# A change to a kernel

A Trainium2 kernel in raw Bass. Each change is traced through the code before it is run; then its result is given, and at the end why.

## The inputs

From the reference program:

~~~python
D_MODEL = 1024
BATCH = 1
SEQ = 512
DEPTH = 1
SB_HEADS = 8
SB_HEAD_DIM = 64
SB_WIDTH = SB_HEADS * SB_HEAD_DIM
SB_BLOCK = 128
GLA_HEADS = 4
GLA_DK = 64
GLA_DV = 128
GLA_KW = GLA_HEADS * GLA_DK
GLA_VW = GLA_HEADS * GLA_DV
GLA_RANK = 16
GLA_TAU = 16.0
GLA_CHUNK = 64
D_FF = 2816
CONV_WIDTH = 3
EPS = 1e-6
IN_SIZES = (SB_WIDTH, SB_WIDTH, SB_WIDTH,
            GLA_KW, GLA_KW, GLA_VW, GLA_VW,
            GLA_RANK,
            D_MODEL, D_MODEL)
IN_TOTAL = sum(IN_SIZES)
DEPTH_2 = 2
N_MIXERS = 2
N_A_LAYERS = (DEPTH_2 + 1) // 2
N_B_LAYERS = DEPTH_2 // 2
CHUNK = 128
GATE_WIDTH = D_MODEL
GATE_GROUPS = 8
GATE_GROUP_DIM = GATE_WIDTH // GATE_GROUPS
WINDOW_DILATIONS = ((128, 1), (512, 4), (2048, 16))
N_DIL_GROUPS = len(WINDOW_DILATIONS)
ATT_HEADS = 8
HEAD_DIM = 64
ATT_WIDTH = ATT_HEADS * HEAD_DIM
N_BUCKETS = 32
MAX_EXACT = N_BUCKETS // 2
REL_MAX_DISTANCE = max(w for w, _ in WINDOW_DILATIONS)
D_FF_2 = 4 * D_MODEL
NEG_INF = -1e30
def setup_inputs(seed=0):
    out = dict(first_inputs(seed))
    for name, value in second_inputs(seed + 1).items():
        if name != "x":
            out[name + "_2"] = value
    return out
def setup_inputs(seed=0):
    import zlib
    import numpy as np
    out = dict(_drawn_inputs(seed))
    spreads = {}
    factors = {'b_gate': 8.0,
     'b_alpha': 2.968,
     'gla_norm_g': 6.777,
     'norm_ffn_g': 3.176,
     'conv_b': 8.0,
     'a_ln_g_2': 2.889,
     'a_ln_b_2': 7.053}
    for name, (base, spread) in spreads.items():
        noise = np.random.default_rng([zlib.crc32(name.encode()), seed]).standard_normal(out[name].shape)
        drawn = base * np.exp(spread * noise) if base else spread * noise
        out[name] = __import__('jax').numpy.asarray(drawn.astype(out[name].dtype))
    for name, factor in factors.items():
        out[name] = (out[name] * factor).astype(out[name].dtype)
    return out
~~~

## The kernel

This version passes the check below. Parts that the changes do not touch are left out, as marked.

~~~python
import math
from contextlib import ExitStack
import numpy as np
import concourse.bass as bass
from concourse import mybir
F32 = mybir.dt.float32
F32R = mybir.dt.float32r
ALU = mybir.AluOpType
ACT = mybir.ActivationFunctionType
AX = mybir.AxisListType.X
P = 128
T = 512
D = 1024
# ... lines 14 to 23 left out
VG = 128
GCH = 64
# ... lines 26 to 31 left out
GLA_PLAN = [("q", 0), ("k", 0), ("decay", 0), ("va", 0), ("cumulate", 0), ("vb", 0), ("scale", 0), ("gate", 0), ("gate", 1),
            ("turn", 0), ("gate", 2), ("states", 0), ("q", 1), ("k", 1), ("decay", 1), ("cumulate", 1), ("outputs", 0), ("va", 1),
            ("scale", 1), ("vb", 1), ("norms", 0),
            ("gate", 3), ("turn", 1), ("gate", 4), ("states", 1), ("gate", 5), ("normed", 0), ("outputs", 1),
# ... lines 36 to 133 left out
HEAD_ROWS = slice(0, 64), slice(64, 128)
# ... lines 135 to 140 left out
        self.eng, self.sem, self.n, self.i, self.step = eng, sem, 0, None, 0
# ... lines 142 to 152 left out
def build(nc, wst, xT, prm, cst, wup, wsT, bs, rb, onehot, fdram, out):
    es = ExitStack()
    with es:
        def sb(name, shape, dt=F32, st=es):
            return st.enter_context(nc.sbuf_tensor(name, shape, dt))
        def sem(name):
            return es.enter_context(nc.semaphore(name))
# ... lines 160 to 178 left out
        eps, eps2, rtok, rtk = few[:, 0:1], few[:, 1:2], few[:, 4:8], few[:, 8:16]
        PS = es.enter_context(nc.psum_tensor("ps", [P, 8 * T], F32))
        def bank(b, n=1):
            return PS[:, b * T:(b + n) * T]
        with ExitStack() as m1:
            o_gla = sb("o_gla", [P, 4, T], F32, m1)
# ... lines 185 to 187 left out
            with ExitStack() as m:
# ... lines 189 to 195 left out
                gqk = sb("gqk", [P, 4, T], F32R, m)
                gtok = sb("gtok", [P, 6, T], F32R, m)
                gatr = sb("gatr", [P, 4, T], F32R, m)
                gstr = sb("gstr", [P, 2, 8, P], F32R, m)
                grm = sb("grm", [P, 4, T], F32, m)
# ... lines 201 to 285 left out
        def half_cols(half):
            return slice(half * T // 2, (half + 1) * T // 2)
# ... lines 288 to 301 left out
        def sum_halves():
            both = bank(6)[:, 0:2 * P].rearrange("p (x h d) -> p x h d", x=2, h=2)
            return both[:, :, 0, :], both[:, :, 1, :]
# ... lines 305 to 314 left out
            return tile[:, 0, k, :], tile[:, 1, k, :]
        s_raw = [sem("raw0_loaded"), sem("raw1_loaded")]
        s_hi = sem("unit_hi_done")
        s_split = sem("unit_split_done")
        s_unit = sem("unit_multiplied")
        s_par = sem("params_loaded")
        s_h0 = [sem(f"h{m}_loaded") for m in range(KD)]
        s_pin = sem("decay_inputs_loaded")
        s_con = sem("constants_made")
        s_wz = sem("warm_up_zeroed")
        s_cst = sem("constants_loaded")
        s_free = sem("acc_bank_free")
        s_xhi = sem("x_hi_done")
        s_x = sem("x_split_done")
        s_sqd = sem("square_done")
        s_ss = sem("square_summed")
        s_ssp = sem("square_sums_split")
        s_nmm = sem("mean_square_multiplied")
        s_nsq = sem("rms_done")
        s_rb = sem("inverse_rms_done")
        s_rbb = sem("inverse_rms_spread")
        s_r = sem("operand_split_done")
        s_dch = sem("vector_chain")
        s_ach = sem("scalar_chain")
        s_pch = sem("pool_chain")
        s_gat = sem("gla_scores_copied")
# ... lines 341 to 346 stand in the diff
        s_srs = sem("sb_restarts_made")
        s_gpe = sem("gla_multiplied")
        s_gdv = sem("gla_vector_done")
        s_gac = sem("gla_scalar_done")
        s_gpo = sem("gla_masked")
        s_sqk = sem("sb_qk_split")
        s_spe = sem("sb_multiplied")
        s_svs = sem("sb_values_split")
        s_sbk = sem("sb_stick_and_keep_done")
        s_sgs = sem("sb_gate_sigmoid_done")
        s_spo = sem("sb_masked")
        s_swt = sem("sb_weights_done")
        s_swh = sem("sb_weights_hi_done")
        s_swl = sem("sb_weights_split")
        s_swp = sem("sb_output_halves_swapped")
        s_sob = sem("sb_output_copied")
        s_sig = sem("gate_sigmoid_done")
        s_cv = sem("conv_done")
        s_ge = sem("gelu_done")
        s_gns = sem("gain_products_done")
        s_gnc = sem("gain_roots_done")
        s_cts = sem("token_sums_multiplied")
        s_ctr = sem("token_rms_done")
        s_ctk = sem("token_inverse_rms_done")
        s_csp = sem("token_inverse_rms_spread")
        s_h2 = sem("first_block_normed")
# ... lines 373 to 388 left out
        s_fst = sem("bias_rows_stored")
        s_bld = sem("bias_loaded")
        s_bmm = sem("bias_rows_multiplied")
        s_bdv = sem("bias_rows_copied")
        s_dqk = sem("dilated_qk_split")
        s_dtv = sem("dilated_v_transposed")
        s_dvs = sem("dilated_v_split")
        s_dlo = sem("dilated_logits_multiplied")
        s_dof = sem("dilated_outputs_copied")
        s_min = sem("dilated_maxima_compared")
        s_mex = sem("merge_factors_done")
        s_fac = sem("first_merge_factors_ready")
        s_pmr = sem("first_pairs_merged")
        s_mrg = sem("dilated_merged")
        s_dop = sem("dilated_projection_part")
        s_otr = sem("dilated_outputs_transposed")
        s_dtr = sem("dilated_transposed")
        s_dpv = sem("dilated_values_multiplied")
        s_dad = sem("dilated_bias_added")
        s_dlg = sem("dilated_logits_done")
        s_dco = sem("dilated_outputs_half_copied")
        s_dac = sem("dilated_exp_done")
        s_dhi = sem("dilated_probs_hi_done")
        s_dsp = sem("dilated_probs_split")
        s_perm = sem("dilated_rows_permuted")
        s_out = sem("out_stored")
# ... lines 415 to 420 stand in the diff
            pe.matmul(o, w[0], x[0], start=first, stop=False, **kw)
            pe.matmul(o, w[1], x[0], start=False, stop=False, **kw)
            return pe.matmul(o, w[0], x[1], start=False, stop=done, **kw)
        def mm3_heads(pe, heads, first, done=()):
            for i, (a, b) in enumerate(((0, 0), (1, 0), (0, 1))):
                for x, (o, w, v) in enumerate(heads):
                    ins = pe.matmul(o, w[a], v[b], start=first and i == 0, stop=i == 2, skip_group_check=True)
                    if i == 2 and done:
                        ins.then_inc(done[0], 1)
        @block.sync
        def _(sp):
            for m in range(KD):
                if m < 2:
                    sp.dma_start(raw[:, m, :], wst[m]).then_inc(s_raw[m], 16)
                sp.dma_start(h[:, m, :], xT[m]).then_inc(s_h0[m], 16)
            sp.wait_ge(s_split, 1)
            sp.dma_start(raw[:, 0, :], wst[2]).then_inc(s_raw[0], 16)
            sp.dma_start(con[:, :, :], cst[:, 0:2 * P].rearrange("p (a b) -> p a b", a=2)).then_inc(s_cst, 16)
            sp.dma_start(wu[:, :], wup).then_inc(s_pin, 16)
            sp.dma_start(smask[:, :], cst[:, 2 * P:2 * P + T]).then_inc(s_pin, 16)
            with sp.Fori(0, (NU - 3) // 2, 1) as i:
                for j in range(2):
                    n = 3 + j
                    sp.wait_ge(s_split, at(n - 1, i, 2))
                    sp.dma_start(raw[:, n % 2, :], wst[2 * i + n]).then_inc(s_raw[n % 2], 16)
            for half in range(2):
# ... lines 447 to 452 left out
        def _(pe):
# ... lines 454 to 462 left out
            def dense(u, a, groups, xs, i=None, us=0, as_=0, tick=None, banks=(0, 1), free=False):
                flat = [(g, t) for g, ts in enumerate(groups) for t in ts]
                for n, (g, (j, t, k)) in enumerate(flat):
# ... lines 466 to 471 left out
                    ins = mm3(pe, bank(banks[(a + g) % len(banks)]), w_tile((u + j) % SLOTS, t), xs(k), first, end)
# ... lines 473 to 483 left out
            def two_units(u, a, xs, early, own=None):
                for ks in (range(early), range(early, UT)):
                    for j in range(2):
# ... lines 487 to 490 left out
                        for k in ks:
                            ins = mm3(pe, bank(own[j] if own else (a + j) % 2), w_tile((u + j) % SLOTS, k), xs(k), k == 0, k == UT - 1)
                        if ks[-1] == UT - 1:
                            ins.then_inc(s_unit, 1)
            def loop(name, turns, nu, groups, xs, made, count, before=None, done=0, early=0, own=None):
# ... lines 496 to 504 left out
                else:
                    dense(u, a, groups[:1], fresh(xs, made, count))
                    if before:
                        norm(before)
# ... lines 509 to 515 left out
            def over_partitions(o, hi_, lo_):
                pe.matmul(o, onesr[:, :], hi_, start=True, stop=False)
                return pe.matmul(o, onesr[:, :], lo_, start=False, stop=True)
            def norm(name):
                pe.wait_ge(s_ssp, N0[name])
                over_partitions(bank(7), ssr[:, 0, :], ssr[:, 1, :]).then_inc(s_nmm, 1)
# ... lines 522 to 524 left out
            for k, j in [(k, j) for k in range(KD) for j in range(2)]:
# ... lines 526 to 529 left out
                ins = mm3(pe, bank(j), w_tile(j, k), x_tile(k), k == 0, k == KD - 1)
# ... lines 531 to 541 left out
            def turn(p):
                pe.wait_ge(s_free, A0["gla"] + GLA_UNITS.index(("vb", p)) + 1)
                pe.wait_ge(s_gdc, 3 * p + 3)
                if p:
                    pe.wait_ge(s_gdv, 9)
                    pe.wait_ge(s_gac, 2)
                for n, src in enumerate((gt[:, 7, :], gf[:, 2, :], gf[:, 3, :])):
                    for t in range(NT):
                        ins = pe.transpose(bank(2 + n)[:, t * P:(t + 1) * P], src[:, t * P:(t + 1) * P], ident)
                    ins.then_inc(s_gpe, 1)
                for t in range(NT):
                    c = slice(t * P, (t + 1) * P)
                    mm3_heads(pe, [(bank(5 + x)[:, c], (gqk[r, 2, c], gqk[r, 3, c]), (gqk[r, 0, c], gqk[r, 1, c]))
                                   for x, r in enumerate(HEAD_ROWS)], t == 0, (s_gpe,) if t == NT - 1 else ())
            def states(p):
                pe.wait_ge(s_gdv, 1 + 8 * p + 3)
                for x in range(2):
                    for n in range(7):
                        r = slice(64 * (n % 2), 64 * (n % 2) + 64)
                        c = slice((n // 2) * P, (n // 2 + 1) * P)
                        ins = mm3(pe, sbank(x, n),
                                  (gtok[r, 0, c], gtok[r, 1, c]), (gtok[r, 2 + 2 * x, c], gtok[r, 3 + 2 * x, c]),
                                  n < 2, True, skip_group_check=True)
                    ins.then_inc(s_gpe, 1)
            def outputs(p, q):
                if q < 2:
# ... lines 568 to 578 stand in the diff
                    pe.wait_ge(s_gdv, 1 + 8 * p + 7 + x)
                    over_partitions(bank(2 + x), gatr[:, 2 * x, :], gatr[:, 2 * x + 1, :]).then_inc(s_gpe, 1)
            before = None
            for what, p in GLA_PLAN:
                if (what, p) in GLA_UNITS:
                    n = GLA_UNITS.index((what, p))
                    tick = None
                    if before == "outputs":
                        tick = lambda q: outputs(p_before, q)
                    if n in START_BANKS:
                        dense(U0["gla"] + n, A0["gla"] + n, full(1), x_tile, banks=(START_BANKS[n],) * 2, free=True,
                              tick=lambda q: start_norm() if n == 1 and q == 0 else decay(0) if n == 2 and q == 1 else None)
                    elif n in BEHIND_START:
                        pe.wait_ge(s_free, BEHIND_START[n])
                        dense(U0["gla"] + n, A0["gla"] + n, full(1), x_tile, free=True)
                    elif n:
                        dense(U0["gla"] + n, A0["gla"] + n, full(1), x_tile, tick=tick)
                elif what == "decay":
                    if p:
                        decay(p)
                elif what == "turn":
                    turn(p)
                elif what == "states":
                    states(p)
                elif what == "norms":
                    norms(p)
                before, p_before = what, p
            def branch(n, count=1):
                if n == 1:
                    pe.wait_ge(s_sbk, 8)
                for j in range(n - 1, n - 1 + count):
# ... lines 610 to 616 left out
            for p in range(4):
                u, a = U0["sb"] + SB_PAIR * p, A0["sb"] + SB_PAIR * p
                def units(j, n=1):
                    dense(u + j, a + j, full(n), x_tile)
                def scores():
                    for j in (3, 2, 0, 1):
                        q, k = slice(j * P, (j + 1) * P), slice(0, (j + 1) * P)
                        mm3_heads(pe, [(bank(2 + 3 * x, 3)[:, ZO[j]:ZO[j] + P * (j + 1)],
                                        (sqk[r, 0, q], sqk[r, 1, q]), (sqk[r, 2, k], sqk[r, 3, k])) for x, r in enumerate(HEAD_ROWS)],
                                  j != 0, (s_spe,) if j == 1 else ())
                def weights_turned(x):
                    pe.wait_ge(s_swt, 2 * p + x + 1)
                    if x and p == 3:
                        pe.wait_ge(s_swl, 2 * p + 1)
                    for j in range(NT):
                        for c in range(j + 1):
                            o, i = CO[c] + P * (j - c), ZO[j] + P * c
                            ins = pe.transpose(turned_bank(p, x)[:, o:o + P], stick(x)[:, i:i + P], ident)
                    ins.then_inc(s_spe, 1)
                def products(p=p):
                    pe.wait_ge(s_swl, 2 * p + 2)
                    for x in range(2):
                        w_hi, w_lo = weights_pair(x)
                        for c in range(NT):
                            cols = slice(CO[c], CO[c] + T - P * c)
                            for part, w in enumerate((w_hi, w_lo)):
                                ins = pe.matmul(products_bank(p, x)[:, c * P:], svp[:, x, c, :], w[:, cols], start=c == 0 and part == 0,
                                                stop=part == 1, skip_group_check=True)
                    ins.then_inc(s_spe, 1)
                def values_turned():
                    pe.wait_ge(s_free, a + 3)
                    for c in range(NT):
                        ins = pe.transpose(bank(5)[:, c * P:(c + 1) * P], svf[:, c * P:(c + 1) * P], ident)
                    ins.then_inc(s_spe, 1)
                if p == 0:
                    units(0, 3)
                dense(u + SB_R, a + SB_R, full(1), x_tile,
                      tick=lambda q: products_before() if q == 0 and p else values_turned() if q == 1 else None)
                products_before = products
                pe.wait_ge(s_sqk, 2 * p + 2)
                if p:
                    pe.wait_ge(s_sob, p)
                else:
                    pe.wait_ge(s_gac, 4)
                pe.wait_ge(s_svs, p + 1)
                scores()
                units(SB_G, 2)
                if p < 3:
                    units(SB_Q)
                else:
                    branch(1)
                weights_turned(0)
                if p < 3:
                    units(SB_Q + 1)
                else:
                    branch(2)
                weights_turned(1)
                if p < 3:
                    units(SB_V)
                else:
                    branch(3)
# ... lines 678 to 685 left out
            def token_sums():
                pe.wait_ge(s_ss, S0["ffout"] + 2 * KD)
                for n, src in enumerate((ssum2, ssum)):
                    for t in range(NT):
                        ins = pe.matmul(bank(7)[:, NT * n + t:NT * n + t + 1], src[:, t * P:(t + 1) * P], ones[:, 0:1],
                                        start=n == 0 and t == 0, stop=True, skip_group_check=True)
                ins.then_inc(s_cts, 1)
            def spread():
                pe.wait_ge(s_ctk, 1)
                for n in range(2):
                    for t in range(NT):
                        ins = pe.matmul(bank(7 - n)[:, t * P:(t + 1) * P], rtk[:, NT * n + t:NT * n + t + 1].to_broadcast([P, P]), ident,
                                        start=t == 0, stop=True, skip_group_check=True)
                ins.then_inc(s_csp, 1)
            def positions_mixed(g):
# ... lines 701 to 706 left out
                c = slice(g * P, (g + 1) * P)
                for t in range(NT):
                    both = mixed_halves(g)[:, t, :, :]
                    pe.matmul(both, vr[:, 0, t, c], wsr[:, :, g, :], start=t % 2 == 0, stop=False, skip_group_check=True)
                    ins = pe.matmul(both[:, 0, :], vr[:, 1, t, c], wsr[:, 0, g, :], start=False, stop=True, skip_group_check=True)
                ins.then_inc(s_spa, 1)
            for f in range(2):
                for j in range(4):
                    u = U0["cgv"] + 4 * f + j
                    unit_ready(u)
                    for kk in range(2):
# ... lines 718 to 720 left out
                        for t in range(NT):
# ... lines 722 to 725 left out
                            c = slice(t * P, (t + 1) * P)
                            ins = mm3(pe, bank(CG_BANKS[f][t]), (xhi[:, k, c], xlo[:, k, c]),
# ... lines 728 to 736 left out
            for n in range(2):
                ins = over_partitions(bank(4 + n), wsr[:, 0, 4 * n:4 * n + 4, :], wsr[:, 1, 4 * n:4 * n + 4, :])
# ... lines 739 to 745 left out
            def bias_rows():
                pe.wait_ge(s_dld, 32)
                pe.wait_ge(s_bdv, 1)
                for g in range(4):
                    grp = max(0, g - 1)
                    ins = pe.matmul(bank(2 + g // 2)[0:8, (g % 2) * 256:(g % 2) * 256 + 256], ohs[:, 8 * grp:8 * grp + 8],
                                    ohs[:, 24 + g * 256:24 + (g + 1) * 256], start=g % 2 == 0, stop=True, skip_group_check=True)
                ins.then_inc(s_bmm, 1)
            def mlp(layer, before):
                m_t = lambda k: hl(mh, k)
                for half in range(2):
                    loop(f"up{layer}{half}", 4, 4, full(4), x_tile, s_x, X0[before], None if half else before,
# ... lines 758 to 765 left out
            def last_sums(half):
                tiles = half_tiles(half)
                for part, (made, count, src) in enumerate(((s_ss, S0["down11"] + KD - 1, ssum),
                                                           (s_sqd, S0["down11"] + KD + half, sq[:, (KD - 1) % 2, :]))):
                    pe.wait_ge(made, count)
                    for t in tiles:
                        ins = pe.matmul(bank(7)[:, t:t + 1], src[:, t * P:(t + 1) * P], ones[:, 0:1], start=part == 0 and t == tiles[0],
                                        stop=part == 1, skip_group_check=True)
                ins.then_inc(s_nmm, 1)
            def last_spread(half):
                tiles = half_tiles(half)
                pe.wait_ge(s_rb, N0["down11"] + 1 + half)
                for t in tiles:
                    ins = pe.matmul(bank(6)[:, t * P:(t + 1) * P], rtok[:, t:t + 1].to_broadcast([P, P]), ident, start=t == tiles[0],
                                    stop=True, skip_group_check=True)
                ins.then_inc(s_rbb, 1)
            def last_down(groups, xs):
# ... lines 783 to 787 left out
                for half in range(2):
                    if half:
                        pe.wait_ge(s_free, a + KD - 1)
                    for k in range(2 * UT):
# ... lines 792 to 794 left out
                        ins = mm3(pe, half_bank(half), w_tile(n % SLOTS, k % UT), [x[:, half_cols(half)] for x in xs(k)],
# ... lines 796 to 804 left out
            def logits(n):
# ... lines 806 to 810 left out
                rows = [slice(0, 64), slice(64, 128)]
                if part:
                    c = slice(T - (t + 1) * P, T - t * P)
                    k0 = (t - 1) * P if t else 0
                    blocks = [(2, c, slice(k0, (t + 1) * P), slice(0 if t else P, 2 * P))]
                else:
                    blocks = [(o, slice((3 - t) * P, (4 - t) * P), slice(t * P, (t + 1) * P), slice(o * P, (o + 1) * P)) for o in range(2)]
                for i, (o, q, k, c) in enumerate(blocks):
                    for a, b in ((0, 2), (1, 2), (0, 3)):
                        for x, r in enumerate(rows):
                            ins = pe.matmul(logit_half(n)[:, x, c], dqk[r, o, a, q], dqk[r, o, b, k],
                                            start=n % 2 == 0 and i == 0 and (a, b) == (0, 2), stop=b == 3, skip_group_check=True)
                ins.then_inc(s_dlo, 1)
            def turned(n):
# ... lines 825 to 827 left out
                for x in range(2):
                    for j in range(first_col(n) // P, 2):
                        c = slice(j * P, (j + 1) * P)
                        ins = pe.transpose(step_bank(n)[:, x, c], dp[:, n % 2, x, c], ident)
                ins.then_inc(s_dtr, 1)
            def sums(n):
# ... lines 834 to 840 left out
                for x in range(2):
                    for j in range(first_col(n) // P, 2):
                        o, kt = (2, t - 1 + j) if part else (j, t)
                        v = slice(kt * P + 64 * x, kt * P + 64 * x + 64)
                        c = slice(x * 256 + j * P, x * 256 + (j + 1) * P)
                        both = bank(6)[:, x * P:(x + 1) * P].rearrange("p (h d) -> p h d", h=2)
                        pe.matmul(both, dpt[:, n % 2, 0, c], dvt[:, o, :, v], start=start, stop=False, skip_group_check=True)
                        ins = pe.matmul(both[:, 0, :], dpt[:, n % 2, 1, c], dvt[:, o, 0, v], start=False, stop=True,
                                        skip_group_check=True)
# ... lines 850 to 861 left out
            def out_part(m):
# ... lines 863 to 872 left out
                for k in range(3):
# ... lines 874 to 876 left out
                    ins = mm3(pe, part_bank(m), w_tile(u % SLOTS, f), out_pair(k), k == 0, k == 2 and m < 4)
# ... lines 878 to 915 left out
            for m in LAST_PARTS:
                if m < 4:
                    acc_wait(A0["dilout"] + 4 + m)
                ins = mm3(pe, part_bank(m), w_tile(u % SLOTS, m), out_pair(3), m < 4, True)
                ins.then_inc(s_dop if m != LAST_PARTS[-1] else s_unit, 1)
            def first_up_units():
                u, a = U0["up10"], A0["up10"]
                def tile(j, k):
                    ins = mm3(pe, up_bank(j), w_tile((u + j) % SLOTS, k), x_tile(k), k == 0, k == KD - 1)
# ... lines 925 to 946 left out
        def _(act):
            chain = Chain(act, s_ach)
            def hi(u, i=None, s=0):
# ... lines 950 to 955 left out
                act.activation(whi[:, n % SLOTS, :], raw[:, n % 2, :], ACT.Copy).then_inc(s_hi, 1)
            def x_hi(m, xn, g, sn, i=None, s=0, mi=None):
# ... lines 958 to 960 left out
                if g is not None:
                    act.activation(xhi[:, m, :], hm, ACT.Copy, scale=par[:, 8 * g + m:8 * g + m + 1] if mi is None else
# ... lines 963 to 965 left out
                act.activation(sq[:, sn % 2, :], hm, ACT.Square).then_inc(s_sqd, 1)
            def rms(name):
                act.wait_ge(s_nmm, N0[name] + 1)
                act.activation(rtmp[:, :], bank(7), ACT.Sqrt, bias=eps[:, 0:1], scale=1.0 / D).then_inc(s_nsq, 1)
            def residual(name, turns, nu, ng, g, first=0):
                u, a, sn = U0[name], A0[name], S0[first]
                step = nu // ng if nu >= ng else 1
                with act.Fori(0, turns, 1) as i:
                    for m in range(ng):
                        for j in range(m * step, (m + 1) * step):
                            hi(u + j, i, nu)
                        act.wait_ge(s_free, at(a + m + 1, i, ng))
                        x_hi(i * ng + m, None, g, sn + m, i, ng, i * ng + m)
                rms(first)
            act.dma_start(par[:, 0:NP], prm).then_inc(s_par, 16)
            act.wait_ge(s_con, 1)
            chain(act.activation(rtok[:, 0:1], eps[:, 0:1], ACT.Sqrt))
            for m in range(KD):
                if m in START_WEIGHTS:
                    hi(START_WEIGHTS[m] - LOOK)
                act.wait_ge(s_h0[m], 16)
                if m == 0:
                    act.wait_ge(s_par, 16)
                act.activation(xhi[:, m, :], h[:, m, :], ACT.Copy, scale=par[:, 8 * G_MIX + m:8 * G_MIX + m + 1]).then_inc(s_xhi, 1)
            hi(2 - LOOK)
            for m in range(KD):
# ... lines 992 to 997 stand in the diff
                elif what == "decay":
                    ba = par[:, C_BA + p:C_BA + p + 1]
                    act.wait_ge(s_gdm, p + 1)
                    if p:
                        act.wait_ge(s_gdc, 3 * p)
                    chain(act.activation(gt[:, 1, :], bank(7), ACT.Abs, bias=ba))
                    chain(act.activation(gt[:, 1, :], gt[:, 1, :], ACT.Exp, scale=-1.0))
                    act.activation(gt[:, 1, :], gt[:, 1, :], ACT.Ln, bias=1.0).then_inc(s_gad, 1)
                elif what == "cumulate":
                    act.wait_ge(s_gdc, 3 * p + 2)
                    if p:
                        act.wait_ge(s_gdv, 5)
                    act.activation(gt[:, 4, :], gt[:, 2, :], ACT.Exp, scale=1 / TAU)
                    act.activation(gt[:, 5, :], gt[:, 2, :], ACT.Exp, scale=-1 / TAU)
                    act.activation(gt[:, 6, :], gt[:, 3, :], ACT.Exp, scale=1 / TAU).then_inc(s_gad, 1)
                elif what == "norms":
# ... lines 1014 to 1019 stand in the diff
                act.wait_ge(s_spe, 6 * p + 6)
                if p:
                    act.wait_ge(s_sob, p)
                act.activation(swapped[0:DH, :], products_bank(p, 0)[DH:P, :], ACT.Copy)
                act.activation(swapped[DH:P, :], products_bank(p, 1)[0:DH, :], ACT.Copy).then_inc(s_swp, 1)
            def weights_hi(p, x):
                act.wait_ge(s_spe, 6 * p + 4 + x)
                act.activation(weights_pair(x)[0], turned_bank(p, x)[:, 0:CW], ACT.Copy).then_inc(s_swh, 1)
            for p in range(4):
                u = U0["sb"] + SB_PAIR * p
                E = 6 * p
                def sigmoids(x):
                    act.wait_ge(s_spe, E + 2 + x)
                    z = bank(2 + 3 * x, 3)[:, 0:CW]
                    act.activation(stick(x), z, ACT.Sigmoid)
                    act.activation(keep(x), z, ACT.Sigmoid, scale=-1.0).then_inc(s_sbk, 1)
                hi(u + SB_R)
                if p:
                    outputs_swapped(p - 1)
                hi(u + SB_G)
                act.wait_ge(s_free, A0["sb"] + SB_PAIR * p + SB_R + 1)
                act.activation(sgr[:, 1, :], sgr[:, 0, :], ACT.Sigmoid).then_inc(s_sgs, 1)
                sigmoids(0)
                sigmoids(1)
                hi(u + SB_G + 1)
                if p < 3:
# ... lines 1046 to 1052 left out
            for j in range(KD):
# ... lines 1054 to 1057 left out
                for m in range(2):
                    f = 2 * j + m
                    g, b = (gate(KD + f), 1) if j < 4 else (gate(f - KD), 0)
                    act.activation(g, g, ACT.Sigmoid,
                                   bias=par[:, 8 * (G_BG + b) + f % KD:8 * (G_BG + b) + f % KD + 1]).then_inc(s_sig, 1)
# ... lines 1063 to 1066 left out
            act.activation(par[:, 8 * G_C1:8 * G_C1 + KD], par[:, 8 * G_C1:8 * G_C1 + KD], ACT.Sqrt, bias=eps[:, 0:1]).then_inc(s_gnc, 1)
# ... lines 1068 to 1074 left out
            with act.Fori(0, 2, 1) as i:
                for m in range(4):
# ... lines 1077 to 1082 left out
                    act.activation(xhi[:, k, :], h[:, k, :], ACT.Copy, scale=gain(G_X1)).then_inc(s_xhi, 1)
                    act.activation(sq[:, 0, :], h[:, k, :], ACT.Square).then_inc(s_sqd, 1)
                    act.activation(sq[:, 1, :], h[:, k, :], ACT.Square, scale=gain(G_C1)).then_inc(s_sqd, 1)
# ... lines 1086 to 1090 left out
            for n, e in enumerate((eps2, eps)):
                act.activation(rtk[:, NT * n:NT * n + NT], bank(7)[:, NT * n:NT * n + NT], ACT.Sqrt, bias=e[:, 0:1], scale=1.0 / D).then_inc(s_ctr, 1)
# ... lines 1093 to 1095 left out
            for f in range(2):
# ... lines 1097 to 1100 left out
                for t in range(NT):
                    act.activation(vt[:, t, f * T:(f + 1) * T], bank(CG_BANKS[f][t]), ACT.Gelu, scale=rtk[:, t:t + 1]).then_inc(s_cac, 1)
            def v_hi(t):
                act.wait_ge(s_lnd, t + 1)
                act.activation(vr[:, 0, t, :], vt[:, t, :], ACT.Copy).then_inc(s_vhi, 1)
# ... lines 1106 to 1110 left out
            act.activation(mv[:, :, 2], mv[:, :, 1], ACT.Sqrt, bias=eps[:, 0:1]).then_inc(s_lns, 1)
# ... lines 1112 to 1116 left out
            def gated_hi(g):
                act.wait_ge(s_grw, g + 1)
                act.activation(ugh[:, g, :], rtm[:, g % 2, :], ACT.Copy).then_inc(s_uhi, 1)
# ... lines 1120 to 1133 left out
            def mlp(layer, g):
                for half in range(2):
# ... lines 1136 to 1160 left out
                    else:
# ... lines 1162 to 1170 left out
                        def last_rms(half):
                            t = half_tiles(half)
                            act.wait_ge(s_nmm, N0["down11"] + 1 + half)
                            act.activation(rtok[:, t[0]:t[-1] + 1], bank(7)[:, t[0]:t[-1] + 1], ACT.Sqrt, bias=eps[:, 0:1],
                                           scale=1.0 / D).then_inc(s_nsq, 1)
# ... lines 1176 to 1187 left out
            def attend(tick):
                if tick in OUT_HI_AT:
                    hi(U0["dilout"] + OUT_HI_AT[tick])
                if tick in SUMS_AT:
                    n = SUMS_AT[tick]
                    act.wait_ge(s_dpv, n + 1)
                    act.activation(step_out(n), sum_halves()[0], ACT.Copy).then_inc(s_dco, 1)
                if tick in TURN_AT:
# ... lines 1196 to 1201 left out
                    act.activation(hi3[:, :, c0:], step_bank(n)[:, :, c0:], ACT.Copy).then_inc(s_dhi, 1)
                if tick in LOGITS_AT:
# ... lines 1204 to 1210 left out
                    for x in range(2):
                        ins = act.activation(dp[:, n % 2, x, c0:], dl[:, n % 2, x, c0:], ACT.Exp, bias=o[:, tt, p, NMAX + x:NMAX + x + 1],
# ... lines 1213 to 1232 left out
        def _(dve):
# ... lines 1234 to 1260 left out
            def residual(name, turns, nu, ng, g, own=None):
                u, a = U0[name], A0[name]
                step = nu // ng
                def group(m, b, i=None):
# ... lines 1265 to 1268 left out
                    dve.tensor_tensor(hm, hm, bank(b), ALU.add).then_inc(s_free, 1)
# ... lines 1270 to 1278 left out
                dve.wait_ge(s_unit, at(u + 1, i, us))
                dve.tensor_tensor(dst, bank(a % 2 if b is None else b), rbc[:, :], ALU.mult).then_inc(s_free, 1)
            dve.memset(sq[:, :, :], 0.0).then_inc(s_wz, 1)
            dve.wait_ge(s_par, 16)
            for m in range(KD):
                if m in START_WEIGHTS:
                    lo(START_WEIGHTS[m] - LOOK)
                x_lo(m, m, G_MIX)
            lo(2 - LOOK)
            for m in range(1, KD):
                dve.wait_ge(s_sqd, m + 1)
                if m == 1:
                    dve.tensor_tensor(ssum[:, :], sq8[:, 0, :], sq8[:, 1, :], ALU.add).then_inc(s_ss, 2)
                else:
                    dve.wait_ge(s_ss, m)
                    dve.tensor_tensor(ssum[:, :], ssum[:, :], sq8[:, m, :], ALU.add).then_inc(s_ss, 1)
            lo(0)
            inverse_rms("start")
            dve.wait_ge(s_cst, 16)
            chain(dve.tensor_copy(onesr[:, :], ones))
            rows(U0["ga"], A0["ga"], gt[:, 0, :])
            dve.wait_ge(s_free, 1)
            dve.tensor_copy(ga[:, :], gt[0:16, 0, :]).then_inc(s_gdv, 1)
            def normed(f):
                dve.wait_ge(s_gac, f + 1)
                o = o_gla[:, f, :]
                chain(dve.reciprocal(grm[:, f, :], grm[:, f, :]))
# ... lines 1306 to 1314 stand in the diff
            for what, p in DVE_GLA_PLAN:
                E = 11 * p
                if (what, p) in GLA_UNITS:
                    n = GLA_UNITS.index((what, p))
                    lo(U0["gla"] + n)
                    dst = gate(p) if what == "gate" else gf[:, ("q", "k", "va", "vb").index(what), :]
                    rows(U0["gla"] + n, A0["gla"] + n, dst, b=START_BANKS.get(n))
                elif what == "cumulate":
                    if p == 0:
                        dve.wait_ge(s_pin, 32)
                    ba = par[:, C_BA + p:C_BA + p + 1]
                    dve.wait_ge(s_gad, 2 * p + 1)
                    chain(dve.tensor_scalar(gt[:, 0, :], bank(7), ba, 0.0, ALU.add, ALU.min))
                    chain(dve.tensor_tensor(gt[:, 0, :], gt[:, 0, :], gt[:, 1, :], ALU.subtract))
                    cum = gt[:, 2, :]
                    dve.tensor_tensor_scan(cum, smask[:, :], gt[:, 0, :], 0.0, ALU.mult, ALU.add).then_inc(s_gdc, 1)
                    dve.wait_ge(s_gdc, 3 * p + 1)
                    c3 = cum.rearrange("p (n c) -> p n c", c=GCH)
                    lastc = c3[:, :, GCH - 1:GCH].to_broadcast([P, 8, GCH])
                    dve.tensor_tensor(gt[:, 3, :].rearrange("p (n c) -> p n c", c=GCH), lastc, c3, ALU.subtract).then_inc(s_gdc, 1)
                elif what == "scale":
                    dve.wait_ge(s_gad, 2 * p + 2)
                    dve.wait_ge(s_free, A0["gla"] + GLA_UNITS.index(("k", p)) + 1)
                    chain(dve.scalar_tensor_tensor(gt[:, 0, :], gf[:, 0, :], DH ** -0.5, gt[:, 4, :], ALU.mult, ALU.mult))
                    split(gqk[:, 0, :], gqk[:, 1, :], gt[:, 0, :])
                    chain(dve.tensor_tensor(gt[:, 1, :], gf[:, 1, :], gt[:, 5, :], ALU.mult))
                    split(gqk[:, 2, :], gqk[:, 3, :], gt[:, 1, :])
                    dve.tensor_tensor(gt[:, 7, :], gf[:, 1, :], gt[:, 6, :], ALU.mult).then_inc(s_gdc, 1)
                elif what == "turn":
                    for n in range(3):
                        dve.wait_ge(s_gpe, E + 1 + n)
                        split(gtok[:, 2 * n, :], gtok[:, 2 * n + 1, :], bank(2 + n), s_gdv)
                    for x in range(2):
                        dve.wait_ge(s_gpe, E + 4 + x)
                        dve.tensor_copy(gatt[:, x, :], bank(5 + x)).then_inc(s_gat, 1)
                elif what == "states":
                    for x in range(2):
                        r = slice(64 * x, 64 * x + 64)
                        dve.wait_ge(s_gpe, E + 6 + x)
                        for n in range(1, 8):
# ... lines 1355 to 1357 left out
                            else:
                                chain(dve.scalar_tensor_tensor(gst[r, n, :], gst[r, n - 1, :], gt[r, 4, n * GCH - 1:n * GCH], ds,
                                                               ALU.mult, ALU.add))
                    split(gstr[:, 0, 1:8, :], gstr[:, 1, 1:8, :], gst[:, 1:8, :], s_gdv)
                    for x in range(2):
                        dve.wait_ge(s_gpo, 2 * p + x + 1)
                        split(gatr[:, 2 * x, :], gatr[:, 2 * x + 1, :], gatt[:, x, :], s_gdv)
                elif what == "normed":
                    normed(p)
                if before == "outputs":
                    outputs(p_before)
                before, p_before = what, p
# ... lines 1370 to 1384 left out
            def output(p):
                dve.wait_ge(s_swp, p + 1)
                o = o_sb[:, p, :] if p < 3 else swapped[:, :]
                dve.tensor_tensor(o[0:DH, :], products_bank(p, 0)[0:DH, :], swapped[0:DH, :], ALU.add)
                ins = dve.tensor_tensor(o[DH:P, :], products_bank(p, 1)[DH:P, :], swapped[DH:P, :], ALU.add)
# ... lines 1390 to 1397 left out
            for p in range(4):
# ... lines 1399 to 1411 left out
                def broken(x):
# ... lines 1413 to 1416 left out
                    chain(dve.tensor_tensor_scan(k[:, ::-1], k[:, ::-1], restart[:, ::-1], 1.0, ALU.mult, ALU.add))
                    dve.tensor_tensor(b[:, 0:CW - 1], b[:, 0:CW - 1], k[:, 1:CW], ALU.mult).then_inc(s_swt, 1)
                def gate_rows():
# ... lines 1420 to 1422 left out
                    chain(dve.tensor_tensor(o_gla[:, p, :], o_gla[:, p, :], sgr[:, 1, :], ALU.mult))
# ... lines 1424 to 1430 left out
                if p == 3:
                    split(*ogla_pair(2), o_gla[:, 2, :], s_r)
                    dve.wait_ge(s_spe, E + 3)
                    for k in range(2):
                        split(*ogla_pair(k), o_gla[:, k, :], s_r)
                lo(u + SB_G)
                if p == 3:
                    gate_rows()
                    split(*ogla_pair(3), o_gla[:, 3, :], s_r)
# ... lines 1440 to 1489 left out
            def hidden_tile(m, i=None):
# ... lines 1491 to 1498 left out
                chain(dve.tensor_scalar(t, apad[:, 2:], tap(2), tap(3), ALU.mult, ALU.add))
                chain(dve.scalar_tensor_tensor(t, apad[:, 1:T + 1], tap(1), t, ALU.mult, ALU.add))
                dve.scalar_tensor_tensor(t, apad[:, 0:T], tap(0), t, ALU.mult, ALU.add).then_inc(s_cv, 1)
# ... lines 1502 to 1546 left out
            for g in range(KD):
                ins = dve.scalar_tensor_tensor(bsb[:, g, :], bank(4 + g // 4)[:, g % 4 * P:(g % 4 + 1) * P], par[:, C_LNB + g:C_LNB + g + 1],
                                               bsb[:, g, :], ALU.mult, ALU.add)
# ... lines 1550 to 1561 left out
            def gated(g):
# ... lines 1563 to 1570 left out
                chain(dve.scalar_tensor_tensor(m4, halves[:, :, 1, :], gain, row, ALU.mult, ALU.add))
                dve.scalar_tensor_tensor(m4, halves[:, :, 0, :], gain, m4, ALU.mult, ALU.add).then_inc(s_sgv, 1)
# ... lines 1573 to 1601 left out
            def mlp(layer, g):
                for half in range(2):
# ... lines 1604 to 1641 left out
                    else:
                        for m in range(KD - 1):
# ... lines 1644 to 1647 left out
                            dve.tensor_tensor(hm, hm, bank((A0[dn] + m) % 2), ALU.add).then_inc(s_free, 1)
# ... lines 1649 to 1681 left out
            def weights(p):
# ... lines 1683 to 1688 left out
                chain(dve.tensor_tensor(dA, dA, dB, ALU.add))
# ... lines 1690 to 1692 left out
                if p == 3:
# ... lines 1694 to 1696 left out
                    dve.tensor_tensor(oA[:, :, 3, 0:DEN], oA[:, :, 3, 0:DEN], oP[:, :, 3, 0:DEN], ALU.add).then_inc(s_mrg, 1)
            def add_part(m, part):
# ... lines 1699 to 1706 left out
                dve.tensor_tensor(h[:, m, :], h[:, m, :], part_bank(m), ALU.add).then_inc(s_free, 1)
# ... lines 1708 to 1718 left out
            def logits_masked(n):
# ... lines 1720 to 1727 left out
                dve.tensor_tensor(dl[:, n % 2, :, c0:], z[:, :, c0:256], bias_of(p)[:, :, b0 + c0:b0 + 256],
                                  ALU.add).then_inc(s_dad, 1)
                dve.wait_ge(s_dad, n + 1)
                dve.tensor_reduce(o[:, tt, p, NMAX:ROW], dl[:, n % 2, :, c0:], AX, ALU.max, negate=True).then_inc(s_dlg, 1)
            def attend(tick):
# ... lines 1733 to 1736 left out
                if tick in SUMS_AT:
                    n = SUMS_AT[tick]
                    dve.wait_ge(s_dco, n + 1)
                    dve.tensor_tensor(step_out(n), sum_halves()[1], step_out(n), ALU.add).then_inc(s_dof, 1)
# ... lines 1741 to 1782 left out
            def last_add(half):
                hm = h[:, KD - 1, half_cols(half)]
                dve.wait_ge(s_half, half + 1)
                dve.tensor_tensor(hm, hm, half_bank(half), ALU.add).then_inc(s_free, 1)
# ... lines 1787 to 1804 left out
        def _(pool):
            chain = Chain(pool, s_pch)
            def sum_squares(name, tiles=KD):
                for m in range(tiles):
# ... lines 1809 to 1812 left out
                    else:
                        pool.wait_ge(s_ss, n)
                        ins = pool.tensor_tensor(ssum[:, :], ssum[:, :], sq[:, n % 2, :], ALU.add)
                    ins.then_inc(s_ss, 1)
            pool.memset(eps2[:, :], EPS * EPS)
            pool.memset(eps[:, :], EPS).then_inc(s_con, 1)
            for p in range(2):
                for x in range(2):
# ... lines 1821 to 1824 left out
                    pool.memset(a3[0:GCH, :, GCH:P], 0.0).then_inc(s_gpo, 1)
# ... lines 1826 to 1832 left out
            for p in range(4):
                for x in range(2):
                    pool.wait_ge(s_sbk, 2 * p + x + 1)
                    for j in range(NT):
                        d = stick_and_keep(x, slice(ZO[j] + P * j, ZO[j] + P * j + P))
# ... lines 1838 to 1840 left out
            for f in range(KD):
# ... lines 1842 to 1844 left out
                pool.tensor_tensor(yf[:, f % 2, :], gate(f), gate(KD + f), ALU.add).then_inc(s_yad, 1)
            sum_squares("wout")
            for m in range(KD):
                for n, dst in ((2 * m, ssum), (2 * m + 1, ssum2)):
# ... lines 1849 to 1851 left out
                    else:
                        pool.wait_ge(s_ss, S0["ffout"] + n - 1)
                        ins = pool.tensor_tensor(dst[:, :], dst[:, :], sq[:, n % 2, :], ALU.add)
# ... lines 1855 to 1860 left out
            for p in range(4):
# ... lines 1862 to 1870 left out
                pool.tensor_tensor(o, o, oP[:, :, p, 0:DEN], ALU.add).then_inc(s_pmr, 1)
# ... lines 1872 to 1889 left out
def constants():
    keep = np.tile((np.arange(T) % GCH != 0).astype(np.float32), (P, 1))
# ... lines 1892 to 1901 left out
def stream(a):
# ... lines 1903 to 1906 left out
    cols = [first[what](p) for what, p in GLA_UNITS] + [o for o in (OFF_Q, OFF_K, OFF_V)]
# ... lines 1908 to 1964 left out
~~~

## The check

Each version is built for the chip and then run in the instruction-level simulator with its race detector on. The run must end, and the outputs must be finite and agree with the reference within bounds. A version can fail by a data race, a semaphore race, a deadlock, NaN or inf, wrong values, a read of memory that it has not written, or a refusal by the build. The simulator fills memory that was never written with NaN and refuses most reads of bytes that still belong to an earlier tile. The race detector takes semaphore waits and drains, with what follows from them, as order. Queue order serves between TensorE's matmuls and transposes, except in the row-tile case below; on another engine it does not order a compute instruction's write after an earlier compute instruction's read, whatever the distance. It also counts as data races, when nothing orders them, two engines on one PSUM bank and 32-partition quadrant, reads included; two matmuls from different row tiles of one tiling mode into one bank and quadrant; and two Pool instructions in which different Q7 cores both read or both write the same 16 partitions, the cores being counted from each operand's start partition. A wait on an engine's compute instruction covers its earlier compute instructions. Most reads of SBUF or PSUM bytes last written under another tensor's name are refused, padding included.

## Change 1, to the kernel above

~~~diff
--- before.py
+++ after.py
@@ -341,6 +341,7 @@
         s_gdm = sem("decay_multiplied")
         s_gdc = sem("decay_vector_done")
         s_gad = sem("decay_scalar_done")
+        s_goc = sem("gla_outputs_half_copied")
         s_gdn = sem("gla_outputs_normed")
         s_yad = sem("branches_added")
         s_lnd = sem("v_normalized")
@@ -415,6 +416,8 @@
         s_fin = sem("out_ready")
         s_half = sem("last_half_multiplied")
         block = es.enter_context(nc.Block())
+        def gla_out(x):
+            return bank((5, 2)[x], 2).rearrange("p (t h c) -> p t h c", h=2, c=P)
         def sbank(x, n):
             return bank((2, 3, 4, 7)[2 * x + n % 2])[:, (n // 2) * P:(n // 2 + 1) * P]
         def mm3(pe, o, w, x, first, done, **kw):
@@ -568,11 +571,14 @@
                     pe.wait_ge(s_gdv, 1 + 8 * p + 5 + q)
                     for t in range(NT):
                         c = slice(t * P, (t + 1) * P)
-                        mm3(pe, bank(5 + q)[:, c], (gtok[:, 2 + 2 * q, c], gtok[:, 3 + 2 * q, c]),
-                            (gatr[:, 2 * q, c], gatr[:, 2 * q + 1, c]), t == 0, True, skip_group_check=True)
+                        both = gla_out(q)[:, t, :, :]
+                        pe.matmul(both, gtok[:, 2 + 2 * q, c], gatr[:, 2 * q:2 * q + 2, c], start=t % 2 == 0, stop=False,
+                                  skip_group_check=True)
+                        pe.matmul(both[:, 0, :], gtok[:, 3 + 2 * q, c], gatr[:, 2 * q, c], start=False, stop=True, skip_group_check=True)
                 for n in range(1, 8) if q == 3 else ():
                     c = slice(n * GCH, (n + 1) * GCH)
-                    mm3_heads(pe, [(bank(5 + x)[:, c], (gstr[r, 0, n, :], gstr[r, 1, n, :]), (gqk[r, 0, c], gqk[r, 1, c]))
+                    half = slice((n % 2) * GCH, (n % 2 + 1) * GCH)
+                    mm3_heads(pe, [(gla_out(x)[:, n // 2, 0, half], (gstr[r, 0, n, :], gstr[r, 1, n, :]), (gqk[r, 0, c], gqk[r, 1, c]))
                                    for x, r in enumerate(HEAD_ROWS)], False, (s_gpe,) if n == 7 else ())
             def norms(p):
                 for x in range(2):
@@ -992,6 +998,7 @@
                 act.activation(sq8[:, m, :], h[:, m, :], ACT.Square).then_inc(s_sqd, 1)
             hi(0)
             rms("start")
+            before = None
             for what, p in GLA_PLAN:
                 if (what, p) in GLA_UNITS:
                     hi(U0["gla"] + GLA_UNITS.index((what, p)))
@@ -1014,6 +1021,12 @@
                     for x in range(2):
                         act.wait_ge(s_gpe, 11 * p + 10 + x)
                         act.activation(grm[:, 2 * p + x, :], bank(2 + x), ACT.Sqrt, bias=eps[:, 0:1], scale=1.0 / VG).then_inc(s_gac, 1)
+                if before == "outputs":
+                    for x in range(2):
+                        act.wait_ge(s_gpe, 11 * p_before + 8 + x)
+                        act.activation(o_gla[:, 2 * p_before + x, :].rearrange("p (t c) -> p t c", c=P), gla_out(x)[:, :, 0, :],
+                                       ACT.Copy).then_inc(s_goc, 1)
+                before, p_before = what, p
             for j in range(3):
                 hi(U0["sb"] + j)
             def outputs_swapped(p):
@@ -1306,9 +1319,10 @@
                 dve.scalar_tensor_tensor(o, o, par[:, C_GG + f:C_GG + f + 1], grm[:, f, :], ALU.mult, ALU.mult).then_inc(s_gdn, 1)
             def outputs(p):
                 for x in range(2):
-                    dve.wait_ge(s_gpe, 11 * p + 8 + x)
+                    dve.wait_ge(s_goc, 2 * p + x + 1)
                     o = o_gla[:, 2 * p + x, :]
-                    chain(dve.tensor_copy(o, bank(5 + x)))
+                    o4 = o.rearrange("p (t c) -> p t c", c=P)
+                    chain(dve.tensor_tensor(o4, gla_out(x)[:, :, 1, :], o4, ALU.add))
                     chain(dve.tensor_tensor(gatt[:, x, :], o, o, ALU.mult))
                     split(gatr[:, 2 * x, :], gatr[:, 2 * x + 1, :], gatt[:, x, :], s_gdv)
             before = None
~~~

### Trace

1. Hunks in order.
- Semaphore `s_goc` is added.
- `gla_out(x)` is added: x=0 gives banks 5 and 6, x=1 gives banks 2 and 3, viewed as t=4, h=2, c=128 (4*2*128 = 1024 fp32 columns, two banks).
- PE `outputs`: products go to `gla_out(q)` as one 256-column matmul plus one 128-column matmul per t. State products go to h=0 of `gla_out(x)`.
- ACT: `before` is initialised. After the plan item that follows "outputs", h=0 is copied to `o_gla`, incrementing `s_goc`.
- DVE `outputs`: it waits on `s_goc` instead of `s_gpe`, then adds h=1 to `o_gla`.

2. Shapes and arithmetic. `gatr[:, 2 * q:2 * q + 2, c]` is [128, 2, 128], hi then lo, against an output of [128, 2, 128]. h=0 receives v_hi·a_hi, h=1 receives v_hi·a_lo, and the second matmul adds v_lo·a_hi to h=0. These are the three products of `mm3`. Each output is at most 256 fp32 columns and lies in one bank: t=0,1 in the first, t=2,3 in the second. Legal.

3. Are the written bits right? For t=0, `start` is true and clears the bank's bits on all four quadrants. t=1 has `start=False` on columns 256-511, whose bits are clear, so it overwrites. t=2 starts the next bank and t=3 follows the same way. The second matmul finds its bits set and accumulates. For the states, n=1 goes to tile 0, columns 64-127; n=2 to tile 1, columns 0-63; n=7 to tile 3, columns 64-127. All have first=False and land on written h=0 columns. The Trainium skill's PSUM page gives exactly this behaviour: set bits add, clear bits overwrite.

4. Do row tiles collide in `mm3_heads`? Head 0 uses rows 0:64 and writes bank 5 or 6. Head 1 uses rows 64:128 and writes bank 2 or 3. The banks are distinct.

5. May banks 5 and 6 be overwritten at q=0? They held the scores of `turn`, read by DVE in `dve.tensor_copy(gatt[:, x, :], bank(5 + x))`. PE waits `s_gdv` for 1+8p+5. The DVE counts are: `ga` 1, turn splits 3, `gstr` 1, `gatr` x=0 1. The fifth comes after both copies on DVE, and a wait covers that engine's earlier instructions. Ordered.

6. May banks 2 and 3 be overwritten at q=1? `sbank(0, n)` used them, and the DVE reads in "states" precede the `gstr` split. The wait for 1+8p+6 covers those reads. The turn reads of banks 2 and 3 come earlier still.

7. ACT and DVE readers. ACT waits `s_gpe` for 11p+8+x. Turn gives 3+2, states 2, outputs 2 (counts 8 and 9), norms 2 (10 and 11), so the count matches. Each head's last matmul increments separately. The copy for x=0 waits for 8 and reads banks 5 and 6, whose last write is the matmul that increments; head 1's final matmul goes to bank 3. DVE waits `s_goc` for 2p+x+1, so the same-bank reads of ACT and DVE for one x are in order. While DVE works on x=0 in banks 5 and 6, ACT reads banks 2 and 3. No conflict there. The DVE add has one PSUM input and one SBUF input, which is legal.

8. ACT progress. For p=0 the plan runs outputs 0, va 1, scale 1, vb 1, norms 0. ACT issues `hi` for va 1 and then waits for `s_gpe` 8 and 9. PE produces these in ticks inside va 1, whose weights were split ahead, as `hi(2 - LOOK)` followed by `hi(0)` indicates. PE's input for them is `s_gdv` 6 and 7, from DVE's "states" item, which depends on no ACT item after this point. No cycle shows in the printed lines; `DVE_GLA_PLAN` is left out.

9. Who uses banks 2 and 3 next? PE `norms(p)`: `pe.wait_ge(s_gdv, 1 + 8 * p + 7 + x)`, then `over_partitions(bank(2 + x), ...)`. For p=0, x=0 the wait is for 8. The eighth increment is the split of `gatr` for x=0 in DVE `outputs(0)`. At that point DVE has read only banks 5 and 6. It still has to wait for `s_goc` 2 and run `dve.tensor_tensor(o4, gla_out(x)[:, :, 1, :], o4, ALU.add)` with x=1, which reads banks 2 and 3. PE may meanwhile write all of bank 2 with `start=True`, where head 1's tiles 0 and 1 sit.

10. Does the chain behind `s_gdv` 8 cover the ACT copy of x=1? It implies `s_goc` 1, hence the ACT copy of x=0 only. The copy of x=1 from banks 2 and 3 is the next ACT instruction and is not covered. Previously head 1's output was in bank 6, so the wait of 7+x was enough: bank 2 was free long before.

11. Does some wait in PE's units va 1 or vb 1 close this? `norms(0)` follows vb 1 on PE. Unit vb 1 alternates on banks 0 and 1, so its bank was last used two units back, by k 1, whose rows DVE handles before outputs 0. Even the rows of va 1 come before DVE's `outputs(0)`, which runs after the item following "outputs". Weights for vb 1 are split LOOK units ahead, also before that point. The exact waits inside `dense` are left out, but bank reuse and look-ahead demand nothing later. `s_gdv` 9 is first awaited for x=1, after the bank 2 write, and again in `turn(1)`, too late.

12. Remaining places. `turn(1)` waits `s_gdv` 9 and `s_gac` 2, which covers banks 2, 3, 5 and 6. The stick-breaking scores wait `s_gac` 4. For p=1 `norms(1)` carries the same short wait.

13. Weighing. Layout, accumulation and counts hold. The fault is bank 2: PE's write in `norms(p)` for x=0 against the ACT and DVE reads of `gla_out(1)`. The long vb 1 unit may hide it in time, so values could come out right, but no semaphore orders the pair. A race detector that takes only waits as order should report it in `norms(0)`. The forecast is a data race.

Verdict before the run: it fails with a data race (chance of passing: 6 in 100).

### Result

The version failed with a data race.

~~~text
PsumBankConflict: PSUM bank conflict (core 0): PE WRITE(ps) and the earlier DVE READ(ps) both use PSUM bank 2, partitions 0-31, and nothing orders them: the earlier instruction is DVE instruction #92 and engine PE is only synchronized with DVE instructions through #91.
Prior Instruction I-10845 : DVE TensorTensor wait:S[gla_outputs_half_copied]>=2 out=[dt.float32@o_gla_set+512:[[2048, 128], [1, 512]]] in=[dt.float32@ps_set+1152:[[4096, 128], [256, 4], [1, 128]], dt.float32@o_gla_set+512:[[2048, 128], [1, 512]]] op=AluOpType.add  update:S[vector_chain]++1
Current Instruction I-583 :  PE Matmult wait:S[gla_vector_done]>=8 out=[dt.float32@ps_set+1024:[[4096, 128], [1, 512]]] in=[dt.float32r@gatr_set:[[2048, 128], [1, 512]], dt.float32r@onesr_set:[[128, 128], [1, 128]]] start_tensor_calc=True stop_tensor_calc=False tile_size=(128, 128) tile_position=(0, 0) 
~~~

## Trying a fix

Steps 9 and 10 found it: PE's bank 2 write waits for `s_gdv` 8, DVE #92 reads `ps` from column 1152 after `s_goc` 2, and PE covers only #91. The repair here supplies count 9, from the x=1 split behind that read, before either bank is written.

~~~diff
--- before.py
+++ after.py
@@ -583,5 +583,5 @@
             def norms(p):
                 for x in range(2):
-                    pe.wait_ge(s_gdv, 1 + 8 * p + 7 + x)
+                    pe.wait_ge(s_gdv, 1 + 8 * p + 8)
                     over_partitions(bank(2 + x), gatr[:, 2 * x, :], gatr[:, 2 * x + 1, :]).then_inc(s_gpe, 1)
             before = None
~~~

Count 9, or 17 for p=1, comes from DVE after its x=1 add, which itself waited for the second ACT copy, so both readers of banks 2 and 3 are covered. No deadlock is added: nothing before that count needs `norms(p)`, and x=1 already awaited it. The remaining risk is a second fault in the new layout or in left-out lines; the printed later users of banks 2, 3, 5 and 6 look ordered. Chance of passing: 90 in 100.

The patched version passed the check.

The pass confirms that count 9 (17 for `p` = 1) orders both readers of banks 2 and 3 before the norms, and that nothing awaited before it needs `norms(p)`; the patched version was not run on a chip. The patch cures the fault and keeps the whole change. It gives up the overlap of the x=0 norm with DVE's x=1 work.

## Why change 1 failed

The deciding rule, from the check and the Trainium skill's PSUM page, is that two engines on one bank and quadrant need an order. Before the change head 1 sat in bank 6, and the DVE reads of bank 2 lay before increment 8 of `s_gdv`.

On a chip (not run) an overlap raises `PSUM_COLLISION`. An early matmul also overwrites partial sums not yet read.

The trace in hindsight. The forecast of a data race was right, and steps 9 and 10 decided it. Recounted, the `s_gdv` values 6 to 9 and the `s_gpe` values 8 and 9 hold. Step 11 rests on left-out lines of `dense` and of `DVE_GLA_PLAN`; the failing run settles that doubt, since no hidden wait orders the pair. Step 8 rests on the same left-out plan, and the patched version's pass settles it. The ACT copy of x=1 in step 10 and the `norms(1)` hazard in step 12 were not reported; the patched wait covers both, since DVE's x=1 add itself waits for that copy and the line serves both values of `p`.

To carry over. When a change moves or widens a PSUM result into other banks, recount for each later writer of those banks whether its semaphore value covers each engine's last read of the new tenant, not just of the old one.
